# A change to a kernel

A Trainium2 kernel in raw Bass. Each change is traced through the code before it is run; then its result is given, and at the end why.

## The inputs

From the reference program:

~~~python
D_MODEL = 1024
BATCH = 1
SEQ = 256
DEPTH = 2
MIX_WIDTH = D_MODEL
CONV_CH = MIX_WIDTH // 2
CONV_GROUPS = 8
CONV_K = 31
DIFF_WIDTH = MIX_WIDTH - CONV_CH
HEAD_DIM = 64
N_DIFF_HEADS = DIFF_WIDTH // (2 * HEAD_DIM)
D_FF = 2816
NUM_BUCKETS = 32
MAX_DISTANCE = 128
BLOCK_Q = 128
EPS = 1e-6
IN_COLS = 2 * CONV_CH + 3 * DIFF_WIDTH
CHUNK = 64
N_MIXERS = 2
N_A_LAYERS = (DEPTH + 1) // 2
N_B_LAYERS = DEPTH // 2
RET_HEADS = 4
RET_QK_DIM = D_MODEL // RET_HEADS
RET_V_DIM = 2 * RET_QK_DIM
RET_V_WIDTH = RET_HEADS * RET_V_DIM
RET_IN_WIDTH = 2 * D_MODEL + 2 * RET_V_WIDTH
ROPE_BASE = 10000.0
SGU_BLOCK = 128
SGU_GROUPS = 8
SGU_FFN = 6 * D_MODEL
SGU_HALF = SGU_FFN // 2
SGU_GROUP_DIM = SGU_HALF // SGU_GROUPS
PEER_HEADS = 8
PEER_NKEYS = 128
PEER_EXPERTS = PEER_NKEYS * PEER_NKEYS
PEER_KEY_DIM = 256
PEER_HALF = PEER_KEY_DIM // 2
PEER_TOPK = 16
PEER_TOKEN_BLOCK = 128
_drawn_inputs = setup_inputs
def setup_inputs(seed=0):
    out = dict(first_inputs(seed))
    for name, value in second_inputs(seed + 1).items():
        if name != "x":
            out[name + "_2"] = value
    return out
def setup_inputs(seed=0):
    import zlib
    import numpy as np
    out = dict(_drawn_inputs(seed))
    spreads = {}
    factors = {'ffn1_norm': 3.404,
     'conv_norm': 10.678,
     'q_norm': 4.033,
     'k_norm': 4.764,
     'subln_norm': 3.705,
     'ffn2_norm': 4.675,
     'norm_mix_2': 2.771,
     'norm_ffn_2': 23.808,
     'sgu_b_in_2': 8.0,
     'sgu_ln_g_2': 27.723,
     'sgu_ln_b_2': 64.0,
     'sgu_b_s_2': 11.794}
    for name, (base, spread) in spreads.items():
        noise = np.random.default_rng([zlib.crc32(name.encode()), seed]).standard_normal(out[name].shape)
        drawn = base * np.exp(spread * noise) if base else spread * noise
        out[name] = __import__('jax').numpy.asarray(drawn.astype(out[name].dtype))
    for name, factor in factors.items():
        out[name] = (out[name] * factor).astype(out[name].dtype)
    return out
~~~

## The kernel

This version passes the check below. Parts that the changes do not touch are left out, as marked.

~~~python
import math
import numpy as np
import concourse.bass as bass
from concourse import mybir
from contextlib import ExitStack
FP = mybir.dt.float32
FR = mybir.dt.float32r
HF = mybir.dt.float16
U32 = mybir.dt.uint32
I32 = mybir.dt.int32
ALU = mybir.AluOpType
ACT = mybir.ActivationFunctionType
X = mybir.AxisListType.X
T = 256
D = 1024
KT = 8
L = 2
EPS = 1e-6
BLK = 8
UNIT = BLK * 128
NRAW = 3
NPAIR = 4
NEG = -1e30
NRING = 38
NLATE = 5
COLS = {}
def _col(name, n):
    at = sum(c for _, c in COLS.values())
    COLS[name] = (at, n)
# ... lines 30 to 41 left out
NCOL = sum(c for _, c in COLS.values())
class Queue:
    def __init__(self, sem):
        self.sem, self.count, self.items, self.seen = sem, 0, [], {}
    def wait(self, *tokens):
        for t in tokens:
            if t is None:
                continue
            if isinstance(t, list):
                self.wait(*t)
                continue
            sem, value = t
            if self.seen.get(id(sem), 0) < value:
                self.seen[id(sem)] = value
                self.items.append(lambda e, sem=sem, value=value: e.wait_ge(sem, value))
    def do(self, fn, after=(), mark=True):
        self.wait(*after)
        if not mark:
            self.items.append(fn)
            return None
        self.count += 1
        self.items.append(lambda e: fn(e).then_inc(self.sem, 1))
        return (self.sem, self.count)
    def dma(self, dst, src, sem, value, after=()):
        self.wait(*after)
        self.items.append(lambda e: e.dma_start(dst, src).then_inc(sem, 16))
        return (sem, value)
    def emit(self, e):
        for item in self.items:
            item(e)
class Slots:
    def __init__(self, bufs):
        self.bufs, self.at, self.tokens = bufs, -1, [[] for _ in bufs]
    def take(self):
        self.at = (self.at + 1) % len(self.bufs)
        return self.at, self.bufs[self.at], self.tokens[self.at]
    def free(self, i, *tokens):
        self.tokens[i] = list(tokens)
def build(nc, a, out):
    ctx = ExitStack()
    with ctx:
        def sb(name, shape, dt=FP):
            return ctx.enter_context(nc.sbuf_tensor(name, shape, dt))[:]
        def sem(name):
            return ctx.enter_context(nc.semaphore(name))
        pe, act, dve, pool, sp = (Queue(sem(f"s_{n}")) for n in ("pe", "act", "dve", "pool", "sp"))
        x = sb("x", [128, KT, T])
        hh_ = sb("h_hi", [128, KT, T], FR)
        hl_ = sb("h_lo", [128, KT, T], FR)
        sq = sb("sq", [128, 2, T])
        tmp_h = sb("tmp_h", [128, 3, T])
        ident = sb("ident", [128, 128])
        ones = sb("ones", [128, 128])
        half1 = sb("half1", [128, 128])
        iota = sb("iota", [128, 128], HF)
        iota16 = sb("iota16", [128, 16], HF)
        cols = sb("cols", [128, NCOL])
        epsc = sb("epsc", [128, 2])
        rr = sb("rr", [128, T])
        rcol = sb("rcol", [128, 2])
        rdiag = tmp_h[:, 2, :].rearrange("p (a b) -> p a b", a=2)
        mod = sb("mod", [128, L, 48])
        gs = sb("gs", [128, L, 16])
        lam = sb("lam", [128, 20])
        subg = sb("subg", [128, L])
        raw_t = sb("raw", [128, NRAW, 2 * UNIT])
        whi = sb("w_hi", [128, NPAIR, UNIT], FR)
        wlo = sb("w_lo", [128, NPAIR, UNIT], FR)
        NA = 29000
        arena_at = (nc.sbuf_base + 31) // 32 * 32
        sb("arena", [128, NA])
        def place(at, *shape, dt=FP):
            n = int(np.prod(shape))
            assert at % 8 == 0 and at + (n if dt is not HF else (n + 1) // 2) <= NA
            v = nc.alloc_sbuf_tensor_at(f"at{at}_{nc.next_id()}", [128, n], dt, offset=arena_at + 4 * at)[:]
            if len(shape) > 1:
                names = "abcd"[:len(shape)]
                v = v.rearrange(f"p ({' '.join(names)}) -> p {' '.join(names)}",
                                **{k: s for k, s in zip(names[1:], shape[1:])})
            return v
        psum = [ctx.enter_context(nc.psum_tensor(f"ps{i}", [128, 512], FP))[:] for i in range(8)]
        scratch = nc.dram_tensor("bias_rows", (4, 384), FP, kind="Internal").ap()
        def col(name, l=0):
            c, n = COLS[(name, l)]
            return cols[:, c:c + n]
        A_BIAS = NA - 4 * 384
        class Carve:
            def __init__(self):
                self.at = 0
            def __call__(self, *shape, dt=FP):
                v = place(self.at, *shape, dt=dt)
                n = int(np.prod(shape))
                self.at += (n if dt is not HF else (n + 1) // 2) + 7 & ~7
                return v
        order = []
        def add(src, n, lo="v", n0=0):
            for i in range(n0, n0 + n):
                order.append((src[i], lo))
        for l in range(L):
            add(a["ffn1_gu"][l], 22)
            add(a["ffn1_down"][l], 11)
            add(a["w_in"][l], 8)
            add(a["w_v"][l], 2)
            add(a["w_out"][l], 4)
            add(a["ffn2_gu"][l], 22)
            add(a["ffn2_down"][l], 11)
        spread, n_ada, seen = [], 0, 0
        for src, lo in order:
            spread.append((src, lo))
            seen += 1
            while n_ada < 48 and n_ada < seen * 48 // (len(order) - 2):
                spread.append((a["ada_w_2"][n_ada // 24][n_ada % 24], ("ada", n_ada)))
                n_ada += 1
        assert n_ada == 48
        order = spread
        def add_peer(l):
            for n in range(8):
                add(a["peer_q"][l], 1, "p", n)
                if n >= 1:
                    add(a["peer_u"][l], 1, "p", n - 1)
            add(a["peer_u"][l], NRING // 2 - 7, "p", 7)
            for n in range(64):
                add(a["peer_v"][l], 1, "v", n)
                if n + NRING // 2 < 64:
                    add(a["peer_u"][l], 1, "p", n + NRING // 2)
        add(a["ret_qk"], 8)
        add(a["ret_v"], 8)
        add(a["ret_g"], 8)
        add(a["ret_out"], 8)
        add_peer(0)
        add(a["sgu_v"], 12)
        add(a["sgu_u"], 12)
        add(a["sgu_out"], 12)
        add_peer(1)
        raw_sems = [sem(f"s_r{i}") for i in range(NRAW)]
        t_raw = {}
        def fetch(k, after):
            if k < len(order):
                t_raw[k] = sp.dma(raw_t[:, k % NRAW, :], order[k][0], raw_sems[k % NRAW], 16 * (k // NRAW + 1), after=after)
        class Stream:
            def __init__(self):
                self.chunk, self.half = 0, 0
                self.ready, self.n_split, self.n_used = [], 0, 0
                self.pair_free = [[] for _ in range(NPAIR)]
            def split(self):
                src, lo = order[self.chunk]
                raw = raw_t[:, self.chunk % NRAW, self.half * UNIT:(self.half + 1) * UNIT]
                if isinstance(lo, tuple):
                    n = 2 * lo[1] + self.half
                    c = mod[:, n // 48, n % 48:n % 48 + 1]
                    t = dve.do(lambda e: e.tensor_tensor_reduce(raw, raw, crow, 1.0, 0.0, ALU.mult, ALU.add, c),
                               after=[t_raw[self.chunk], t_crow])
                    self.t_ada = t
                else:
                    i = self.n_split % NPAIR
                    self.n_split += 1
                    hi, low = whi[:, i, :], wlo[:, i, :]
                    t = act.do(lambda e: e.activation(hi, raw, ACT.Copy), after=[t_raw[self.chunk], *self.pair_free[i]])
                    eng = dve if lo == "v" else pool
                    t = eng.do(lambda e: e.tensor_tensor(low, raw, hi.bitcast(FP), ALU.subtract), after=[t, *self.pair_free[i]])
                    self.ready.append((hi, low, t, i, src))
                self.half += 1
                if self.half == 2:
                    fetch(self.chunk + NRAW, [t])
                    self.half = 0
                    self.chunk += 1
            def ahead(self):
                while self.n_split - self.n_used < NPAIR and self.chunk < len(order):
                    self.split()
            def next(self, src):
                self.ahead()
                self.n_used += 1
                hi, low, t, i, at = self.ready.pop(0)
                assert at.tensor.name == src.tensor.name and at.offset == src.offset, (at, src)
                return hi, low, t, i
            def free(self, i, tok):
                self.pair_free[i] = [tok]
        stream = Stream()
        class Blocks:
            def __init__(self, src, n=0):
                self.src, self.n, self.k = src, 2 * n, BLK
            def take(self):
                if self.k == BLK:
                    self.hi, self.lo, self.tok, self.slot = stream.next(self.src[self.n // 2])
                    self.n += 1
                    self.k = 0
                c = slice(self.k * 128, (self.k + 1) * 128)
                self.k += 1
                return self.hi[:, c], self.lo[:, c], self.tok
            def used(self, tok):
                if self.k == BLK:
                    stream.free(self.slot, tok)
            def last(self):
                return self.k == BLK
        banks = Slots(psum[0:6])
        sum_bank = psum[7]
        conv_bank = psum[6]
        def mm(o, lhs, rhs, start, stop, after=(), mark=False, loose=False):
            return pe.do(lambda e: e.matmul(o, lhs, rhs, start=start, stop=stop, **({"skip_group_check": True} if loose else {})),
                         after=after, mark=mark)
        def mm3(o, lhs, rhs, start, stop, after=(), mark=False, loose=False):
            mm(o, lhs[0], rhs[0], start, False, after=after, loose=loose)
            mm(o, lhs[0], rhs[1], False, False, loose=loose)
            return mm(o, lhs[1], rhs[0], False, stop, mark=mark, loose=loose)
        def project(blocks, o, rhs, rhs_toks, after=()):
            n = len(rhs)
            for k in range(n):
                hi, lo, tok = blocks.take()
                last = k == n - 1 or blocks.last()
                t = mm3(o, (hi, lo), rhs[k], k == 0, k == n - 1, after=[tok, rhs_toks[k], *(after if k == 0 else ())], mark=last)
                blocks.used(t)
            return t
        def project_rows(src, n, cols_done, t_h):
            vb = [banks.take() for _ in range(2)]
            for u in range(4):
                hi, lo, tok, slot = stream.next(src[2 * n + u // 2])
                for tt in range(2):
                    ts_ = slice(tt * 128, (tt + 1) * 128)
                    for k in range(2):
                        kk = 2 * u + k
                        c = slice(k * 512, (k + 1) * 512)
                        t = mm3(vb[tt][1], (hh_[:, kk, ts_], hl_[:, kk, ts_]), (hi[:, c], lo[:, c]), kk == 0, kk == 7,
                                after=[tok, t_h[kk], *(vb[tt][2] if kk == 0 else ())], mark=k == 1)
                    if u == 3:
                        banks.free(vb[tt][0], cols_done(tt, vb[tt][1], t))
                stream.free(slot, t)
        def split(hi, lo, src, after, after_hi=()):
            t = act.do(lambda e: e.activation(hi, src, ACT.Copy), after=[*after, *after_hi])
            return dve.do(lambda e: e.tensor_tensor(lo, src, hi.bitcast(FP), ALU.subtract), after=[t])
        hk = [(hh_[:, k, :], hl_[:, k, :]) for k in range(KT)]
        s_c = [sem(f"s_c{i}") for i in range(8)]
        t_x = act.dma(x, a["x"], s_c[0], 16)
        t_cols = act.dma(cols, a["cols"], s_c[1], 16)
        t_id = act.dma(ident, a["ident"], s_c[2], 16)
        t_half = act.dma(half1, a["half1"], s_c[3], 16)
        iof = tmp_h[:, 0, 0:144]
        crow = place(A_BIAS - D, D)
        t_cr = act.dma(crow, a["c_2"].partition_broadcast(128), sem("s_cr"), 16)
        t_iof = act.dma(iof, a["iota"], s_c[4], 16)
        t_ones = dve.do(lambda e: e.memset(ones, 1.0))
        dve.do(lambda e: e.memset(epsc[:, 0:1], EPS), mark=False)
        t_eps = dve.do(lambda e: e.memset(epsc[:, 1:2], 0.0))
        t_io = dve.do(lambda e: e.tensor_copy(iota, iof[:, 0:128]), after=[t_iof])
        t_io = dve.do(lambda e: e.tensor_copy(iota16, iof[:, 128:144]))
        act.wait(t_cols, t_x, t_eps)
        dve.wait(t_cols, t_x, t_eps)
        pe.wait(t_ones, t_id, t_half, t_x)
        pool.wait(t_cols)
        t_lams = [None]
        def lambdas():
            t = dve.do(lambda e: e.tensor_tensor(lam[:, 0:4], col("lam_q"), col("lam_k"), ALU.mult))
            bi, b, fr = banks.take()
            t = mm(b[:, 0:4], ones, lam[:, 0:4], True, True, after=[t, *fr], mark=True)
            t = act.do(lambda e, b=b: e.activation(lam[:, 4:8], b[:, 0:4], ACT.Exp), after=[t])
            banks.free(bi, t)
            t = dve.do(lambda e: e.tensor_tensor(lam[:, 8:10], lam[:, 6:8], lam[:, 4:6], ALU.subtract), after=[t])
            for l in range(L):
                li = 0.8 - 0.6 * math.exp(-0.3 * l)
                dve.do(lambda e, l=l, li=li: e.tensor_scalar(lam[:, 10 + l:11 + l], lam[:, 8 + l:9 + l], -li, None, ALU.add), after=[t])
                t_lams[0] = dve.do(lambda e, l=l, li=li: e.tensor_scalar(subg[:, l:l + 1], col("subln_norm", l), 1.0 - li, None, ALU.mult))
        t_crow = act.do(lambda e: e.activation(crow, crow, ACT.Silu), after=[t_cr])
        for k in range(NRAW):
            fetch(k, [t_x])
        def rstd(r, bank_ap, t_sum, width, after=()):
            t1 = act.do(lambda e: e.activation(r, bank_ap, ACT.Sqrt, scale=1.0 / width, bias=epsc[:, 0:1]),
                        after=[t_sum, *after])
            return dve.do(lambda e: e.reciprocal(r, r), after=[t1]), t1
        state = {"sq": [[], []], "tmp": [[t_io], [], []], "sum_free": [], "conv_free": []}
        def square(m, tok):
            j = m % 2
            return act.do(lambda e: e.activation(sq[:, j, :], x[:, m, :], ACT.Square), after=[tok, *state["sq"][j]])
        def sum_square(m, tok, first, last):
            j = m % 2
            for tt in range(2):
                t = mm(sum_bank[:, tt:tt + 1], sq[:, j, tt * 128:(tt + 1) * 128], ones[:, 0:1], first and tt == 0, last,
                       after=[tok, *(state["sum_free"] if first else ())], mark=tt == 1, loose=True)
            state["sq"][j] = [t]
            if last:
                state["sum"] = t
        def token_scale():
            t = act.do(lambda e: e.activation(rcol, sum_bank[:, 0:2], ACT.Sqrt, scale=1.0 / D, bias=epsc[:, 0:1]), after=[state["sum"]])
            t = dve.do(lambda e: e.reciprocal(rcol, rcol), after=[t])
            for tt in range(2):
                t1 = dve.do(lambda e, tt=tt: e.tensor_scalar(rdiag[:, tt, :], ident, rcol[:, tt:tt + 1], None, ALU.mult), after=[t])
                t2 = mm(sum_bank[:, 128 + tt * 128:256 + tt * 128], ones, rdiag[:, tt, :], True, True, after=[t1], mark=tt == 1)
            t = act.do(lambda e: e.activation(rr, sum_bank[:, 128:384], ACT.Copy), after=[t2])
            state["sum_free"] = [t]
            return t
        def scale_split(m, tok, gains):
            g = gains[:, m:m + 1]
            t = act.do(lambda e: e.activation(hh_[:, m, :], x[:, m, :], ACT.Copy, scale=g), after=[tok])
            return dve.do(lambda e: e.scalar_tensor_tensor(hl_[:, m, :], x[:, m, :], g, hh_[:, m, :].bitcast(FP), ALU.mult, ALU.subtract), after=[t])
        def norm(src_toks, gains, shifts=None, dst=None):
            t_r = token_scale()
            toks, t_hi = [], {}
            def lower(m):
                o = tmp_h[:, m % 3, :]
                t = dve.do(lambda e: e.tensor_tensor(hl_[:, m, :], o, hh_[:, m, :].bitcast(FP), ALU.subtract), after=[t_hi[m]])
                state["tmp"][m % 3] = [t]
                toks.append(t)
            for m in range(KT):
                o = tmp_h[:, m % 3, :] if dst is None else dst[:, m, :]
                t = dve.do(lambda e, m=m, o=o: e.scalar_tensor_tensor(o, x[:, m, :], gains[:, m:m + 1], rr, ALU.mult, ALU.mult),
                           after=[t_r, src_toks[m], *(state["tmp"][m % 3] if dst is None else ())])
                if dst is not None:
                    toks.append(t)
                    continue
                if shifts is not None:
                    t = act.do(lambda e, m=m, o=o: e.activation(o, o, ACT.Identity, bias=shifts[:, m:m + 1]), after=[t])
                t_hi[m] = act.do(lambda e, m=m, o=o: e.activation(hh_[:, m, :], o, ACT.Copy), after=[t])
                if m >= 1:
                    lower(m - 1)
            if dst is None:
                lower(KT - 1)
            return toks
        def add_out(blocks, rhs, rhs_toks, t_x, scale, next_gains=None):
            toks, t_h = [], []
            for m in range(KT):
                bi, b, fr = banks.take()
                t = project(blocks, b[:, 0:T], rhs, rhs_toks, after=fr)
                if m >= 1:
                    sum_square(m - 1, t_sq, m == 1, False)
                s = scale if isinstance(scale, float) else scale[:, m:m + 1]
                t = dve.do(lambda e, m=m, b=b, s=s: e.scalar_tensor_tensor(x[:, m, :], b[:, 0:T], s, x[:, m, :], ALU.mult, ALU.add),
                           after=[t, t_x[m]])
                banks.free(bi, t)
                toks.append(t)
                t_sq = square(m, t)
                if next_gains is not None:
                    t_h.append(scale_split(m, t, next_gains))
            sum_square(KT - 1, t_sq, False, True)
            return toks, t_h
        arena_free = [[]]
        def ffn(l, which, t_x, t_h, next_gains, hooks={}):
            carve = Carve()
            a_hi, a_lo = carve(22, T, dt=FR), carve(22, T, dt=FR)
            sg = [carve(2, T) for _ in range(2)]
            assert carve.at <= A_BIAS - D
            t_sg = [[], []]
            t_r = token_scale()
            gu = Blocks(a[f"{which}_gu"][l])
            t_a = []
            t_s = {}
            def activate(f):
                i = f % 2
                t = dve.do(lambda e: e.tensor_tensor(sg[i][:, 0], sg[i][:, 0], sg[i][:, 1], ALU.mult), after=[t_s[f]])
                t = split(a_hi[:, f, :], a_lo[:, f, :], sg[i][:, 0], [t])
                t_sg[i] = [t]
                t_a.append(t)
            for f in range(22):
                if f in hooks:
                    hooks[f]()
                bi, b, fr = banks.take()
                project(gu, b[:, 0:T], hk, t_h, after=fr)
                t = project(gu, b[:, T:2 * T], hk, t_h)
                i = f % 2
                if f >= 1:
                    activate(f - 1)
                t = dve.do(lambda e, b=b, i=i: e.tensor_tensor(sg[i], b.rearrange("p (a b) -> p a b", a=2), rr.unsqueeze(1).broadcast_to([128, 2, T]), ALU.mult),
                           after=[t, t_r, *t_sg[i], *arena_free[0]])
                banks.free(bi, t)
                stream.ahead()
                t_s[f] = act.do(lambda e, i=i: e.activation(sg[i][:, 0], sg[i][:, 0], ACT.Silu), after=[t])
            activate(21)
            t_x = add_out(Blocks(a[f"{which}_down"][l]), [(a_hi[:, f, :], a_lo[:, f, :]) for f in range(22)], t_a, t_x, 0.5, next_gains)
            arena_free[0] = [t_x[0][-1]]
            return t_x
        bias = place(A_BIAS, 4, 384)
        relb = place(12288, 4)[0:64, :]
        oh = place(12304, 384)[0:64, :]
        brow = place(12688, 384)[0:4, :]
        anti = place(13072, 128)
        skew = place(13200, 1024)
        s_bl = sem("s_bl")
        t_rb = act.dma(relb, a["rel_bias"], s_c[5], 16)
        t_oh = act.dma(oh, a["onehot"], s_c[6], 16)
        t_an = act.dma(anti, a["anti"], s_c[7], 16)
        s_bi = sem("s_bi")
        t_b = [None, None]
        def bias_rows():
            bi, b, fr = banks.take()
            t = mm(b[0:4, 0:384], relb, oh, True, True, after=[t_rb, t_oh, *fr], mark=True)
            t = dve.do(lambda e: e.tensor_copy(brow, b[0:4, 0:384]), after=[t])
            banks.free(bi, t)
            t = pool.dma(scratch, brow, s_bi, 16, after=[t])
            for hh in range(4):
                t_b[0] = pool.dma(skew[:, hh * 256:(hh + 1) * 256],
                                  bass.AP(tensor=scratch.tensor, offset=hh * 384, ap=[[1, 128], [1, 256]]), s_bl, 16 * (hh + 1), after=[t])
        def bias_tiles():
            for g in range(2):
                bi, b, fr = banks.take()
                t = mm(b, anti, skew[:, g * 512:(g + 1) * 512], True, True, after=[t_an, t_b[0], *fr], mark=True)
                b3 = b.rearrange("p (h c) -> p h c", h=2)
                dve.do(lambda e, g=g, b3=b3: e.tensor_copy(bias[:, 2 * g:2 * g + 2, 128:384], b3), after=[t], mark=False)
                t_b[1] = dve.do(lambda e, g=g, b3=b3: e.tensor_copy(bias[:, 2 * g:2 * g + 2, 0:128], b3[:, :, 128:256]))
                banks.free(bi, t_b[1])
        def mixer(l, t_x, t_h, next_gains):
            carve = Carve()
            u = carve(4, 286)
            y = carve(4, T)
            ytmp = carve(2, T)
            qk = carve(4, 2, T)
            v = carve(2, 512)
            s = [carve(2, 384) for _ in range(4)]
            ac = [carve(384) for _ in range(4)]
            aT = [carve(384) for _ in range(2)]
            sqa = [carve(2, T) for _ in range(4)]
            rs_ = [carve(2 * T) for _ in range(2)]
            diag = [carve(128) for _ in range(4)]
            cat_hi, cat_lo = carve(8, T, dt=FR), carve(8, T, dt=FR)
            sg = [carve(2, T) for _ in range(2)]
            ctmp = [carve(T) for _ in range(2)]
            nm = carve(32)
            den = carve(32)
            assert carve.at <= A_BIAS - D
            t_ct, t_rs, t_sqa = [[], []], [[], []], [[] for _ in range(4)]
            t_r = token_scale()
            win = Blocks(a["w_in"][l])
            dve.wait(*arena_free[0])
            act.wait(*arena_free[0])
            pool.wait(*arena_free[0])
            t_pad = dve.do(lambda e: e.memset(u[:, :, 0:30], 0.0))
            cw = col("conv_w", l)
            cb = col("conv_b", l)
            t_y = [None] * 4
            t_u, t_sg = [], [[], []]
            def tap(k, i):
                return cw[:, k * 4 + i:k * 4 + i + 1]
            def conv_dve(k):
                if k == 0:
                    t_y[0] = dve.do(lambda e: e.tensor_scalar(y[:, 0, :], u[:, 0, 0:T], tap(0, 0), cb[:, 0:1], ALU.mult, ALU.add),
                                    after=[t_u[0], t_pad])
                else:
                    t_y[0] = dve.do(lambda e: e.scalar_tensor_tensor(y[:, 0, :], u[:, 0, k:k + T], tap(k, 0), y[:, 0, :], ALU.mult, ALU.add),
                                    after=[t_y[0]])
            t_dg = [[] for _ in range(4)]
            def conv_pe(n):
                i, k, j = 1 + n // 31, n % 31, n % 4
                t = act.do(lambda e: e.activation(diag[j], ident, ACT.Copy, scale=tap(k, i)), after=t_dg[j])
                t = mm(conv_bank[:, 0:T], diag[j], u[:, i, k:k + T], k == 0, k == 30,
                       after=[t, t_u[i], t_pad, *(state["conv_free"] if k == 0 else ())], mark=True)
                t_dg[j] = [t]
                if k == 30:
                    t_y[i] = act.do(lambda e: e.activation(y[:, i, :], conv_bank[:, 0:T], ACT.Identity, bias=cb[:, i:i + 1]), after=[t])
                    state["conv_free"] = [t_y[i]]
            todo_dve, todo_pe = list(range(31)), list(range(62))
            def fill(n_dve, n_pe):
                for k in todo_dve[:n_dve]:
                    conv_dve(k)
                for k in todo_pe[:n_pe]:
                    conv_pe(k)
                del todo_dve[:n_dve], todo_pe[:n_pe]
            def conv_pool():
                i = 3
                for k in range(31):
                    if k == 0:
                        t_y[i] = pool.do(lambda e: e.tensor_scalar(y[:, i, :], u[:, i, 0:T], tap(0, i), cb[:, i:i + 1], ALU.mult, ALU.add),
                                         after=[t_u[i], t_pad])
                    else:
                        j = k % 2
                        t = pool.do(lambda e, k=k, j=j: e.tensor_scalar(ytmp[:, j, :], u[:, i, k:k + T], tap(k, i), None, ALU.mult),
                                    after=[t_y[i]])
                        t_y[i] = pool.do(lambda e, j=j: e.tensor_tensor(y[:, i, :], y[:, i, :], ytmp[:, j, :], ALU.add), after=[t])
            def glu(i):
                bi, b, fr = banks.take()
                project(win, b[:, 0:T], hk, t_h, after=fr)
                t = project(win, b[:, T:2 * T], hk, t_h)
                j = i % 2
                t = dve.do(lambda e: e.tensor_tensor(sg[j], b.rearrange("p (a b) -> p a b", a=2), rr.unsqueeze(1).broadcast_to([128, 2, T]), ALU.mult),
                           after=[t, t_r, *t_sg[j]])
                banks.free(bi, t)
                t1 = act.do(lambda e: e.activation(sg[j][:, 1], sg[j][:, 1], ACT.Sigmoid), after=[t])
                t2 = dve.do(lambda e: e.tensor_tensor(u[:, i, 30:286], sg[j][:, 0], sg[j][:, 1], ALU.mult), after=[t1])
                t_sg[j] = [t2]
                t_u.append(t2)
            qkb, t_qk = {}, [None] * 4
            def qk_project(i):
                bi, b, fr = banks.take()
                project(win, b[:, 0:T], hk, t_h, after=fr)
                t = project(win, b[:, T:2 * T], hk, t_h)
                t = dve.do(lambda e: e.tensor_tensor(qk[:, i], b.rearrange("p (a b) -> p a b", a=2), rr.unsqueeze(1).broadcast_to([128, 2, T]), ALU.mult),
                           after=[t])
                banks.free(bi, t)
                qkb[i] = act.do(lambda e: e.activation(sqa[i], qk[:, i], ACT.Square), after=[t])
            def qk_norm(i):
                t1 = qkb[i]
                b2i, b2, fr2 = banks.take()
                t2 = mm(b2, half1, sqa[i].rearrange("p a b -> p (a b)"), True, True, after=[t1, *fr2], mark=True)
                t_sqa[i] = [t2]
                j = i % 2
                r = rs_[j]
                t_r, t_b2 = rstd(r, b2, t2, 64, after=t_rs[j])
                banks.free(b2i, t_b2)
                for w, nn in ((0, "q_norm"), (1, "k_norm")):
                    t3 = dve.do(lambda e, w=w, nn=nn: e.scalar_tensor_tensor(
                        qk[:, i, w, :], qk[:, i, w, :], col(nn, l), r[:, w * T:(w + 1) * T], ALU.mult, ALU.mult), after=[t_r])
                t_rs[j] = [t3]
                t_qk[i] = t3
            t_v = []
            def v_done(tt, b, t):
                t2 = act.do(lambda e: e.activation(v[:, tt, :], b, ACT.Copy, scale=rcol[:, tt:tt + 1]), after=[t, t_r])
                t_v.append(t2)
                return t2
            t_e = [None] * 4
            def scores(hh):
                sj = s[hh]
                for m in range(2):
                    bi, b, fr = banks.take()
                    q = qk[64 * m:64 * m + 64, hh, 0, :]
                    k_ = qk[64 * m:64 * m + 64, hh, 1, :]
                    mm(b[:, 0:128], q[:, 0:128], k_[:, 0:128], True, True, after=[t_qk[hh], *fr])
                    t = mm(b[:, 128:384], q[:, 128:256], k_, True, True, mark=True)
                    t = dve.do(lambda e, b=b, m=m: e.scalar_tensor_tensor(
                        sj[:, m, :], b[:, 0:384], 0.125, bias[:, hh, :], ALU.mult, ALU.add), after=[t, t_b[1]])
                    banks.free(bi, t)
                    c = hh * 4 + m * 2
                    dve.do(lambda e, m=m, c=c: e.tensor_reduce(nm[:, c:c + 1], sj[:, m, 0:128], X, ALU.max, negate=True), after=[t], mark=False)
                    t = dve.do(lambda e, m=m, c=c: e.tensor_reduce(nm[:, c + 1:c + 2], sj[:, m, 128:384], X, ALU.max, negate=True))
                    act.do(lambda e, m=m, c=c: e.activation(sj[:, m, 0:128], sj[:, m, 0:128], ACT.Exp, bias=nm[:, c:c + 1], accum_out=den[:, c:c + 1]),
                           after=[t], mark=False)
                    t_e[hh] = act.do(lambda e, m=m, c=c: e.activation(sj[:, m, 128:384], sj[:, m, 128:384], ACT.Exp, bias=nm[:, c + 1:c + 2], accum_out=den[:, c + 1:c + 2]))
            t_comb = [None] * 4
            def combine(hh):
                c, acj, sj = hh * 4, ac[hh], s[hh]
                t = dve.do(lambda e: e.reciprocal(den[:, c:c + 4], den[:, c:c + 4]), after=[t_e[hh]])
                t = dve.do(lambda e: e.tensor_scalar(den[:, c + 2:c + 4], den[:, c + 2:c + 4], lam[:, 10 + l:11 + l], None, ALU.mult), after=[t, t_lams[0]])
                dve.do(lambda e: e.tensor_scalar(acj[:, 0:128], sj[:, 0, 0:128], den[:, c:c + 1], None, ALU.mult), after=[t], mark=False)
                t = dve.do(lambda e: e.tensor_scalar(acj[:, 128:384], sj[:, 0, 128:384], den[:, c + 1:c + 2], None, ALU.mult))
                dve.do(lambda e: e.scalar_tensor_tensor(acj[:, 0:128], sj[:, 1, 0:128], den[:, c + 2:c + 3], acj[:, 0:128], ALU.mult, ALU.add), after=[t], mark=False)
                t_comb[hh] = dve.do(lambda e: e.scalar_tensor_tensor(acj[:, 128:384], sj[:, 1, 128:384], den[:, c + 3:c + 4], acj[:, 128:384], ALU.mult, ALU.add))
            t_aT, t_tr, ob = [[], []], [None] * 4, {}
            def turn(hh):
                bi, b, fr = banks.take()
                pe.wait(t_comb[hh], *fr)
                for z in range(3):
                    t = pe.do(lambda e, z=z: e.transpose(b[:, z * 128:(z + 1) * 128], ac[hh][:, z * 128:(z + 1) * 128], ident), mark=z == 2)
                t_tr[hh] = act.do(lambda e: e.activation(aT[hh % 2], b[:, 0:384], ACT.Copy), after=[t, *t_aT[hh % 2]])
                banks.free(bi, t_tr[hh])
            def attend(hh):
                bi, b, fr = banks.take()
                aTj = aT[hh % 2]
                mm(b[:, 0:T], v[:, 0, hh * 128:(hh + 1) * 128], aTj[:, 0:256], True, False, after=[t_tr[hh], *t_v, *fr])
                t = mm(b[:, 128:T], v[:, 1, hh * 128:(hh + 1) * 128], aTj[:, 256:384], False, True, mark=True)
                t_aT[hh % 2] = [t]
                t1 = act.do(lambda e: e.activation(sqa[hh][:, 0, :], b[:, 0:T], ACT.Square), after=[t, *t_sqa[hh]])
                ob[hh] = (bi, b, t1)
            t_cat = [None] * 8
            def finish(hh):
                bi, b, t1 = ob[hh]
                b2i, b2, fr2 = banks.take()
                t2 = mm(b2[:, 0:T], ones, sqa[hh][:, 0, :], True, True, after=[t1, *fr2], mark=True)
                t_sqa[hh] = [t2]
                j = hh % 2
                r = rs_[j][:, 0:T]
                t_r, t_b2 = rstd(r, b2[:, 0:T], t2, 128, after=t_rs[j])
                banks.free(b2i, t_b2)
                t3 = dve.do(lambda e: e.scalar_tensor_tensor(ctmp[j], b[:, 0:T], subg[:, l:l + 1], r, ALU.mult, ALU.mult),
                            after=[t_r, *t_ct[j]])
                t_rs[j] = [t3]
                banks.free(bi, t3)
                t_cat[4 + hh] = split(cat_hi[:, 4 + hh, :], cat_lo[:, 4 + hh, :], ctmp[j], [t3])
                t_ct[j] = [t_cat[4 + hh]]
            def conv_finish():
                bi, b, fr = banks.take()
                for i in range(4):
                    t = act.do(lambda e, i=i: e.activation(sqa[i][:, 1, :], y[:, i, :], ACT.Square), after=[t_y[i], *t_sqa[i]])
                    t = mm(b[:, 0:T], ones, sqa[i][:, 1, :], i == 0, i == 3, after=[t, *(fr if i == 0 else ())], mark=i == 3)
                for i in range(4):
                    t_sqa[i] = [*t_sqa[i], t]
                r = rs_[0][:, T:2 * T]
                t_r, t_b = rstd(r, b[:, 0:T], t, 512, after=t_rs[0])
                banks.free(bi, t_b)
                t3 = []
                for i in range(4):
                    t3.append(dve.do(lambda e, i=i: e.scalar_tensor_tensor(y[:, i, :], y[:, i, :], col("conv_norm", l)[:, i:i + 1], r, ALU.mult, ALU.mult),
                                     after=[t_r, t_y[i]]))
                t_rs[0] = [t3[-1]]
                for i in range(4):
                    t = act.do(lambda e, i=i: e.activation(y[:, i, :], y[:, i, :], ACT.Silu), after=[t3[i]])
                    t_cat[i] = split(cat_hi[:, i, :], cat_lo[:, i, :], y[:, i, :], [t])
            for i in range(4):
                glu(i)
                if i >= 1:
                    fill(2, 0)
            conv_pool()
            for i in range(4):
                qk_project(i)
                if i >= 1:
                    qk_norm(i - 1)
                if i >= 2:
                    scores(i - 2)
                fill(4, 4)
            qk_norm(3)
            scores(2)
# ... lines 636 to 655 left out
        def modulation(l):
            t = dve.do(lambda e: e.tensor_tensor(mod[:, l, :], mod[:, l, :], col("ada_b_2", l), ALU.add), after=[stream.t_ada])
            for w, (name, c) in enumerate((("norm_mix_2", 8), ("norm_ffn_2", 32))):
                t2 = dve.do(lambda e, w=w, name=name, c=c: e.scalar_tensor_tensor(
                    gs[:, l, 8 * w:8 * w + 8], mod[:, l, c:c + 8], 1.0, col(name, l), ALU.add, ALU.mult), after=[t])
            return t2
        A_TRI = A_BIAS - D - 3 * T
# ... lines 663 to 665 left out
        def rotary_table():
# ... lines 667 to 677 left out
            MAGIC = 12582912.0
# ... lines 679 to 691 left out
        def retention(t_x, t_mod):
# ... lines 693 to 731 left out
                def v_done(tt, b, t, c=c):
                    t2 = act.do(lambda e: e.activation(v[:, tt, c * 512:(c + 1) * 512], b, ACT.Copy), after=[t])
                    t_v.append(t2)
                    return t2
# ... lines 736 to 739 left out
            def gate(n):
                bi, b, fr = banks.take()
                project(wg, b[:, 0:T], hk, t_h, after=fr)
                t = project(wg, b[:, T:2 * T], hk, t_h)
                t = act.do(lambda e: e.activation(sg[:, 2 * n:2 * n + 2, :].rearrange("p a b -> p (a b)"), b, ACT.Silu), after=[t])
                banks.free(bi, t)
                t_g.append(t)
            def scores(hh):
                bi, b, fr = banks.take()
                for kk in range(2):
                    mm(b[:, 0:T], k_[hh][:, kk, 0:128], q[hh][:, kk, :], kk == 0, kk == 1, after=[t_q[hh], *fr])
                for kk in range(2):
                    t = mm(b[:, T:384], k_[hh][:, kk, 128:256], q[hh][:, kk, 128:256], kk == 0, kk == 1, mark=kk == 1)
                t_pw[hh] = dve.do(lambda e: e.tensor_tensor(pw[hh], b[:, 0:384], dm[:, hh, :], ALU.mult), after=[t, t_d])
                banks.free(bi, t_pw[hh])
            def attend(hh):
                yb[hh] = []
                for e2 in range(2):
                    bi, b, fr = banks.take()
                    for z in range(2):
                        c = hh * 512 + (2 * e2 + z) * 128
                        mm(b[:, z * T:(z + 1) * T], v[:, 0, c:c + 128], pw[hh][:, 0:T], True, False, after=[t_pw[hh], *t_v, *fr])
                        t2 = mm(b[:, z * T + 128:(z + 1) * T], v[:, 1, c:c + 128], pw[hh][:, T:384], False, True, mark=z == 1)
                    j = 2 * (hh % 2) + e2
                    t3 = act.do(lambda e, b=b, j=j: e.activation(sqa[j].rearrange("p a b -> p (a b)"), b, ACT.Square), after=[t2, *t_sqa[j]])
                    yb[hh].append((bi, b, t3))
# ... lines 766 to 791 left out
            for n in range(8):
# ... lines 793 to 795 left out
                if n % 2 == 1:
                    attend(n // 2)
                if n % 2 == 0 and n >= 2:
                    finish(n // 2 - 1)
            finish(3)
# ... lines 801 to 826 left out
            def spatial():
                t = dve.do(lambda e: e.memset(wsT[64:128, :, 0:64], 0.0), after=[t_ws])
                t_w = t
                for g in range(2):
                    bi, b, fr = banks.take()
                    t = mm(b, ones, wsT.rearrange("p a b -> p (a b)")[:, g * 512:(g + 1) * 512], True, True, after=[t_w, *fr], mark=True)
                    t = dve.do(lambda e, g=g, b=b: e.tensor_copy(rs.rearrange("p a b -> p (a b)")[:, g * 512:(g + 1) * 512], b), after=[t])
                    banks.free(bi, t)
                for c in range(24):
                    t_tb[0] = dve.do(lambda e, c=c: e.scalar_tensor_tensor(tb[:, c, :], rs[:, c // 3, :], col("sgu_ln_b_2")[:, c:c + 1], bs[:, c // 3, :], ALU.mult, ALU.add),
                                  after=[t, t_bs])
            t_vv = []
            for c in range(6):
                def v_done(tt, b, t, c=c):
                    sl = v[:, tt, c * 512:(c + 1) * 512]
                    t2 = dve.do(lambda e: e.tensor_tensor(sl, b, bin_[:, c * 512:(c + 1) * 512], ALU.add), after=[t, t_bv])
                    o = tt * 6 + c
                    t_vv.append(act.do(lambda e: e.activation(sl, sl, ACT.Gelu_apprx_tanh, accum_out=st[:, o:o + 1]), after=[t2]))
                    return t2
# ... lines 846 to 850 left out
            def ln_mean():
                for tt in range(2):
                    mu = st[:, 12 + tt:13 + tt]
                    t = dve.do(lambda e, tt=tt, mu=mu: e.tensor_reduce(mu, st[:, tt * 6:tt * 6 + 6], X, ALU.add), after=[t_v])
                    t_mu[tt] = dve.do(lambda e, mu=mu: e.tensor_scalar(mu, mu, -1.0 / 3072, None, ALU.mult), after=[t])
            def ln_squares(n):
                tt, c = n // 6, n % 6
                t_sq[0] = act.do(lambda e: e.activation(junk, v[:, tt, c * 512:(c + 1) * 512], ACT.Square, bias=st[:, 12 + tt:13 + tt],
                                                        accum_out=st[:, 16 + n:17 + n]), after=[t_mu[tt]] + ([t_sq[0]] if n else []))
            def ln_scale(tt):
                mu, rv = st[:, 12 + tt:13 + tt], st[:, 28 + tt:29 + tt]
                t = dve.do(lambda e: e.tensor_reduce(rv, st[:, 16 + tt * 6:22 + tt * 6], X, ALU.add), after=[t_sq[0]])
                t = act.do(lambda e: e.activation(rv, rv, ACT.Sqrt, scale=1.0 / 3072, bias=epsc[:, 0:1]), after=[t])
                t = dve.do(lambda e: e.reciprocal(rv, rv), after=[t])
                for c in range(3):
                    sl = v[:, tt, c * 1024:(c + 1) * 1024]
                    t_vn[tt] = dve.do(lambda e, sl=sl: e.tensor_scalar(sl, sl, mu, rv, ALU.add, ALU.mult), after=[t])
            wu = Blocks(a["sgu_u"])
            t_u, t_z, t_zt = [], [], [[], [], []]
            def u_tiles(n):
                bi, b, fr = banks.take()
                project(wu, b[:, 0:T], hk, t_h, after=fr)
                t = project(wu, b[:, T:2 * T], hk, t_h)
                for z in range(2):
                    t1 = act.do(lambda e, z=z: e.activation(u[:, 2 * n + z, :], b[:, z * T:(z + 1) * T], ACT.Gelu_apprx_tanh,
                                                            bias=col("sgu_b_in_2")[:, 2 * n + z:2 * n + z + 1]), after=[t])
                banks.free(bi, t1)
                t_u.extend([t1, t1])
# ... lines 879 to 917 left out
        def peer(l, t_x):
            fr0 = list(arena_free[0])
            NI = 32
            carve = Carve()
            G = [carve(NI // 2, T) for _ in range(3)]
            scratch_end = carve.at
            R = carve(NRING, T)
# ... lines 925 to 935 left out
            S = [carve(2, 2, 128) for _ in range(2)]
# ... lines 937 to 969 left out
            def u_pair(n):
                bi, b, fr = ub.take()
                project(wu, b[:, 0:T], hk, t_h, after=fr)
                t = project(wu, b[:, T:2 * T], hk, t_h)
                i = (2 * n) % NRING
                t = act.do(lambda e: e.activation(R[:, i:i + 2, :].rearrange("p a b -> p (a b)"), b, ACT.Gelu_apprx_tanh),
                           after=[t, *t_R[i]])
                ub.free(bi, t)
                t_act[n] = t
            BIG = -3.0e38
            t_q, t_s = [[], []], [[], []]
            n_u = 0
            for n in range(8):
# ... lines 983 to 989 left out
                for tt in range(2):
                    for z in range(2):
                        t2 = mm(b[:, (2 * tt + z) * 128:(2 * tt + z + 1) * 128], qT[j][:, z, tt * 128:(tt + 1) * 128], keys[:, 2 * n + z, :], True, True,
                                after=[t_keys, t, *fr], mark=tt == 1 and z == 1)
                t_q[j] = [t2]
                Sj, S2j, vj = S[j], S2[j], vals[j]
# ... lines 996 to 1013 left out
                def flat(v, tt):
                    return v[:, tt].rearrange("p z c -> p (z c)")
# ... lines 1016 to 1092 left out
            def g_products(qt, gg):
# ... lines 1094 to 1097 left out
                for k in range(16):
                    for w in range(2):
                        t = mm(b[:, k * NI:(k + 1) * NI], Bh[j][:, :, k], Ah[j][:, w, :, k], w == 0, w == 1, mark=(k == 15 and w == 1))
                t_bh[j] = t_ah[j] = [t]
                b3 = b.rearrange("p (t z i) -> p z i t", z=2, i=NI // 2)
# ... lines 1103 to 1110 left out
            for gg in range(16):
                if gg < 15:
                    g_onehots(0, gg + 1)
                if late and gg % 2 == 0:
                    u_pair(late.pop(0))
                g_products(0, gg)
# ... lines 1117 to 1119 left out
            NP = 64
            t_p = [[] for _ in range(4)]
            t_ps = {}
            def products(n):
                ir, half, i = (2 * n) % NRING, (2 * n) // 16, (2 * n) % 16
                t = dve.do(lambda e: e.tensor_tensor(R[:, ir:ir + 2, :], R[:, ir:ir + 2, :], G[half % 3][:, i:i + 2, :], ALU.mult),
                           after=[t_act[n], t_G[half]])
                if i == 14:
                    t_Gfree[half % 3] = [t]
                for e2 in range(2):
                    k4 = (2 * n + e2) % 4
                    t_ps[2 * n + e2] = split(p_hi[k4], p_lo[k4], R[:, ir + e2, :], [t, *t_p[k4]])
                t_R[ir] = [t_ps[2 * n + 1]]
            products(0)
            for n in range(NP):
                qt, w16 = n // 16, n % 16
                build = qt < 3 and w16 >= 8
                if build and w16 == 8:
                    g_onehots(qt + 1, 0)
                if n + 1 < NP and not (build and w16 == 15):
                    products(n + 1)
                for e2 in range(2):
# ... lines 1142 to 1146 left out
                    k4 = (2 * n + e2) % 4
                    w_hi, w_lo, tok, slot = stream.next(a["peer_v"][l][n])
                    last = n == NP - 1 and e2 == 1
                    for m in range(8):
                        c = slice(m * 128, (m + 1) * 128)
                        t = mm3(acc[m // 2][:, (m % 2) * T:(m % 2 + 1) * T], (w_hi[:, c], w_lo[:, c]), (p_hi[k4], p_lo[k4]),
                                n == 0 and e2 == 0 and m % 2 == 0, last,
                                after=[tok, t_ps[2 * n + e2], *(acc_free if n == 0 else ())], mark=m == 7, loose=True)
                    t_acc = t
                    stream.free(slot, t)
                    t_p[k4] = [t]
                if build and w16 == 15:
                    products(n + 1)
                if n + NRING // 2 < NP:
# ... lines 1161 to 1202 left out
        def _(e):
            sp.emit(e)
        @block.scalar
        def _(e):
            act.emit(e)
        @block.vector
        def _(e):
            dve.emit(e)
        @block.gpsimd
        def _(e):
            pool.emit(e)
        @block.tensor
        def _(e):
            pe.emit(e)
def _bucket(n):
    nf = np.maximum(n, 1).astype(np.float32)
    large = 16 + (np.log(nf / np.float32(16)).astype(np.float32) / np.float32(math.log(128 / 16)) * np.float32(16)).astype(np.int32)
    return np.where(n < 16, n, np.minimum(large, 31))
def kernel(**inputs):
# ... lines 1222 to 1227 left out
    def blocks(w):
        K, M = w.shape
        t = w.reshape(K // 128, 128, M // 128, 128).transpose(2, 0, 1, 3).reshape(-1, 2 * BLK, 128, 128)
        return _np.ascontiguousarray(t.transpose(0, 2, 1, 3)).reshape(-1, 128, 2048)
    def mix(*ws):
        K = ws[0].shape[0]
        t = _np.stack([w.reshape(K, -1, 128) for w in ws], axis=2)
        return t.reshape(K, -1)
    def rows(w):
        n = w.shape[1] // 512
        t = w.reshape(2, 4, 128, n, 512).transpose(3, 0, 2, 1, 4)
        return _np.ascontiguousarray(t).reshape(2 * n, 128, 2048)
    def colv(w):
        return w.reshape(-1, 128).T
    A = {}
    A["x"] = _np.ascontiguousarray(v["x"].reshape(T, KT, 128).transpose(2, 1, 0))
    cols = _np.zeros((128, NCOL), f4)
    def put(name, l, arr):
        c, n = COLS[(name, l)]
        cols[:arr.shape[0], c:c + n] = arr
# ... lines 1248 to 1266 left out
    A["iota"] = _np.tile(_np.concatenate([_np.arange(128), _np.arange(16)]).astype(f4), (128, 1))
# ... lines 1268 to 1313 left out
    for name, arr in A.items():
        arrays[f"in_{name}"] = arr
        aps[name] = nc.dram_tensor(f"in_{name}", arr.shape, _mybir.dt.from_np(arr.dtype), kind="ExternalInput").ap()
    out = nc.dram_tensor("out_0", (128, KT, T), _mybir.dt.float32, kind="ExternalOutput").ap()
# ... lines 1318 to 1322 left out
~~~

## The check

Each version is built for the chip and then run in the instruction-level simulator with its race detector on. The run must end, and the outputs must be finite and agree with the reference within bounds. A version can fail by a data race, a semaphore race, a deadlock, NaN or inf, wrong values, a read of memory that it has not written, or a refusal by the build. The simulator fills memory that was never written with NaN and refuses most reads of bytes that still belong to an earlier tile.

## Change 1, to the kernel above

~~~diff
--- before.py
+++ after.py
@@ -366,6 +366,7 @@
                            after=[t, t_x[m]])
                 banks.free(bi, t)
                 toks.append(t)
+                stream.ahead()
                 t_sq = square(m, t)
                 if next_gains is not None:
                     t_h.append(scale_split(m, t, next_gains))
@@ -510,6 +511,7 @@
                 t = dve.do(lambda e: e.tensor_tensor(sg[j], b.rearrange("p (a b) -> p a b", a=2), rr.unsqueeze(1).broadcast_to([128, 2, T]), ALU.mult),
                            after=[t, t_r, *t_sg[j]])
                 banks.free(bi, t)
+                stream.ahead()
                 t1 = act.do(lambda e: e.activation(sg[j][:, 1], sg[j][:, 1], ACT.Sigmoid), after=[t])
                 t2 = dve.do(lambda e: e.tensor_tensor(u[:, i, 30:286], sg[j][:, 0], sg[j][:, 1], ALU.mult), after=[t1])
                 t_sg[j] = [t2]
@@ -522,6 +524,7 @@
                 t = dve.do(lambda e: e.tensor_tensor(qk[:, i], b.rearrange("p (a b) -> p a b", a=2), rr.unsqueeze(1).broadcast_to([128, 2, T]), ALU.mult),
                            after=[t])
                 banks.free(bi, t)
+                stream.ahead()
                 qkb[i] = act.do(lambda e: e.activation(sqa[i], qk[:, i], ACT.Square), after=[t])
             def qk_norm(i):
                 t1 = qkb[i]
~~~

### Trace

1. The hunks, in order.
   - `add_out`: `stream.ahead()` after `toks.append(t)`, before `square(m, t)`.
   - `glu`: `stream.ahead()` after `banks.free(bi, t)`, before the Sigmoid.
   - `qk_project`: `stream.ahead()` after `banks.free(bi, t)`, before the Square.
   - Each can emit `split` work: an `act` copy into `whi`, a `dve` or `pool` subtract into `wlo`, an ada reduce on `dve`, and a `fetch` on `sp`. Touched: `raw_t` (3 slots), `whi`/`wlo` (4 slots), `raw_sems`, `mod`, `crow`.

2. What `ahead` does. `while self.n_split - self.n_used < NPAIR and self.chunk < len(order)` splits until four halves are outstanding. `next` calls `ahead` first, then does `n_used += 1`. After a `next`, three splits are outstanding, so a later `ahead` emits one more, into slot `n_split % 4`, which is the slot of the half just taken.

3. Is that slot already released? Split number n_used+3 takes the slot of half n_used-1, the half most recently handed out. Its `pair_free` must hold the token of the last matmul reading it, which `used` sets only when `self.k == BLK`. If `ahead` runs while a half is partly consumed, `pair_free[i]` holds the token of the use four halves earlier, and the overwrite of `whi` is not ordered behind the remaining matmuls. The position of each call inside a half therefore decides.

4. `glu` and `qk_project`. Each makes two `project(win, ..., hk, t_h)` calls, with `len(rhs)` = 8 = BLK. Each call takes exactly one half, and `blocks.used(t)` frees it at k = 8. At the new call the last half is fully used and freed with a marked token, since `last` is true at k = 7. The split waits on `*self.pair_free[i]`. These two places close, as does the existing call in `ffn`, which also follows two 8-block projections.

5. `add_out` from `ffn`. `Blocks(a[f"{which}_down"][l])` with 22 rhs per m. 11 chunks × 2 halves × 8 = 176 = 8 × 22 blocks. After m = 0, 22 blocks are taken: two full halves and 6 of the third, so `self.k` is 6. The third half's slot has not been freed for this use.

6. Slot arithmetic there. Let the third half be number h, slot h % 4. `next` for h ran `ahead` up to n_split = h+4, then n_used = h+1. So n_split - n_used = 3 and the new `ahead` splits number h+4, slot h % 4: the half still in use. `ahead` may first consume any ada halves, which do not count in `n_split`; it still continues until one weight half is split.

7. What orders that write? `act` copies into `whi[:, h % 4]` after `t_raw` and `pair_free[h % 4]`, whose token is the last matmul of half h-4. The matmuls of m = 1 read blocks 6 and 7 of half h, emitted on `pe` afterwards. They wait on `tok`, the old subtract's token for half h, already met. So `hi` and `lo` can be overwritten with half h+4's data before or during those reads.

8. Could another wait order it by accident? The `act` queue is in order and earlier items include the previous m's work; none depends on m = 1 matmuls. The m = 1 matmuls do wait on nothing from the `act` split. `pe` is in order, but `act` observes nothing of m = 1 before the copy. No ordering exists in either direction.

9. Is it a deadlock instead? The `act` copy waits for `t_raw` of a fetched chunk and an already issued matmul token; the `fetch` waits on the split token `t`. No wait points to later work, so no cycle appears.

10. `add_out` from the mixer: `a["w_out"]` has 4 chunks, 8 halves, and `cat` has 8 rhs, so each m ends at k = 8 if it is called with 8 blocks; that call is in omitted lines. It closes on those shapes. For m = 3 and 7 in `ffn`, 88 and 176 blocks are multiples of 8, so the call is safe there; m = 0, 1, 2, 4, 5, 6 are not.

11. Other touched memory. The ada reduce writes `mod` columns and reads `crow` at `A_BIAS - D`, kept clear by `assert carve.at <= A_BIAS - D`. Moving it earlier only changes program order on `dve`; it waits on `t_raw` and `t_crow`. The raw refill waits on the last split of the chunk: for weights the `dve` or `pool` subtract, which follows the `act` copy, for ada the reduce on `dve`. That closes.

12. Forecast. The first `add_out` of `ffn1`, after m = 0, rewrites a weight pair whose last two blocks are still to be read by matmuls on another engine. The Trainium skill's overview says engines run independently and synchronise only through semaphores. No semaphore orders this pair, on every schedule, so the race detector should report it; wrong values would follow only second.

Verdict before the run: it fails with a data race (chance of passing: 4 in 100).

### Result

The version failed with a data race.

~~~text
RaceCondition: Single-core race (core 0)
WRITE(w_hi) without proper synchronization with prior op READ(w_hi) which is PE instruction #1128, but this WRITE is only synchronized with PE instructions through #1126.
Prior Instruction I-15019 :  PE Matmult out=[dt.float32@ps2_set:[[512, 128], [1, 256]]] in=[dt.float32r@at5632_69_70_set+4096:[[5632, 128], [1, 256]], dt.float32r@w_hi_set+2048:[[4096, 128], [1, 128]]] start_tensor_calc=False stop_tensor_calc=False tile_size=(128, 128) tile_position=(0, 0) 
Current Instruction I-1876 : ACT Activation wait:S[s_r2]>=176 out=[dt.float32r@w_hi_set+2048:[[4096, 128], [1, 1024]]] in=[dt.float32@raw_set+4096:[[6144, 128], [1, 1024]], 0, 1, 0] func=ActivationFunctionType.Copy  update:S[s_act]++1
~~~

## Trying a fix

Steps 5 to 7 found it: half 46 sits in slot 2, `w_hi_set+2048`, when `add_out`'s `ahead` writes half 50. The reported read, PE #1128, belongs to `m` = 0's block 16, so it is already unprotected. The call needs a fully used half.

~~~diff
--- before.py
+++ after.py
@@ -367,5 +367,6 @@
                 banks.free(bi, t)
                 toks.append(t)
-                stream.ahead()
+                if blocks.last():
+                    stream.ahead()
                 t_sq = square(m, t)
                 if next_gains is not None:
~~~

With `blocks.last()` true, `used` has stored the final marked matmul in `pair_free`, and the new split waits on it. For 22 blocks per `m` that leaves `m` = 3 and 7. The calls in `glu` and `qk_project` stay, since each follows whole halves. The early splits add waits only on work already emitted, so no cycle appears. The remaining risk lies in left-out callers of `add_out` and left-out users of the arena, and it is small. Chance of passing: 92 in 100.

The patched version passed the check.

The pass confirms the guard in `add_out` and, together with it, the calls kept in `glu` and `qk_project`; it tests none of them alone, and the patched version was not run on a chip. It cures the fault without extra order and gives up the early call in `ffn` for `m` = 0, 1, 2, 4, 5 and 6. Another place for the call, not run here, is `Blocks.used`, right after `stream.free`.

## Why change 1 failed

`split` may overwrite slot `n_split % NPAIR` only behind `pair_free`, and `used` refreshes that only at `self.k == BLK`. Before the change, `Blocks.take` reached `next`, and so `ahead`, only at that point, and the direct call in `ffn` followed two whole halves. A chip could meet the fault too: engines synchronise only through semaphores, so matmuls could read the wrong weights.

The trace in hindsight. Steps 5 and 6 decided it and hold. Step 8's phrase that ACT's earlier items "include the previous m's work" must not be read as covering all of m = 0: before the copy ACT waits on m = 0's matmuls only through half 45, whose slot half 49 reuses, and its first item that waits for the last of them is the `square` after the copy. Steps 7, 8 and 12 left out part of the damage: they followed only blocks 6 and 7, read in m = 1, whereas the message names an m = 0 read already issued but not waited for by ACT.

The failing run settles the first site, `ffn1` after m = 0, and stops there. The patched version passed with the calls in `glu` and `qk_project` in place, which agrees with step 4. Step 10's mixer case rested on a left-out call; the guard in the patched version makes it safe whatever that call passes.

To carry over. When a prefetch call is added between uses of a ring slot, check whether the ring counts slots taken or slots released, and run the loop for trips that stop partway through a slot, here 22 blocks against 8 per half.
